# A change to a kernel

A Trainium2 kernel in Tile. Each change is traced through the code before it is run; then its result is given, and at the end why.

## The inputs

From the reference program:

~~~python
D_MODEL = 1024
BATCH = 1
SEQ = 256
DEPTH = 2
FOX_HEADS = 8
FOX_HEAD_DIM = 64
FOX_WIDTH = FOX_HEADS * FOX_HEAD_DIM
MLA_HEADS = 8
MLA_NOPE_DIM = 64
MLA_ROPE_DIM = 32
MLA_V_DIM = 64
MLA_WIDTH = MLA_HEADS * MLA_V_DIM
D_MIX = FOX_WIDTH + MLA_WIDTH
Q_LORA_RANK = 256
KV_LORA_RANK = 128
ROPE_THETA = 10000.0
IN_WIDTH = 3 * FOX_WIDTH + FOX_HEADS + Q_LORA_RANK + KV_LORA_RANK + MLA_ROPE_DIM
Q_BLOCK = 128
N_GROUPS = 8
EXPERTS_PER_GROUP = 4
N_EXPERTS = N_GROUPS * EXPERTS_PER_GROUP
TOP_K_IN_GROUP = 2
D_EXPERT = 256
EXPERT_BLOCK = 128
NORM_EPS = 1e-6
CONV_CH = D_MODEL // 2
CONV_WIDTH = 31
DIFF_QK_DIM = 64
DIFF_V_DIM = 2 * DIFF_QK_DIM
DIFF_HEADS = D_MODEL // 256
MOBA_HEAD_DIM = 64
MOBA_HEADS = D_MODEL // 128
MOBA_BLOCK = 256
MOBA_TOPK = 3
MOBA_Q_CHUNK = 32
ATTN_Q_BLOCK = 128
D_FF = 4 * D_MODEL
N_BRANCHES = 3
LN_EPS = 1e-5
NEG = -1e30
DEEPNORM_ALPHA = (2.0 * DEPTH) ** 0.25
DEEPNORM_BETA = (8.0 * DEPTH) ** -0.25
COLS_CONV = 2 * CONV_CH
def setup_inputs(seed=0):
    out = dict(first_inputs(seed))
    for name, value in second_inputs(seed + 1).items():
        if name != "x":
            out[name + "_2"] = value
    return out
def setup_inputs(seed=0):
    import zlib
    import numpy as np
    out = dict(_drawn_inputs(seed))
    spreads = {}
    factors = {'q_norm': 4.126,
     'final_norm': 2.898,
     'b_gate_2': 8.0,
     'conv_b_2': 8.0,
     'conv_ln_g_2': 44.344,
     'conv_ln_b_2': 46.475,
     'lam_q1_2': 8.0,
     'lam_k1_2': 8.0,
     'lam_q2_2': 64.0,
     'lam_k2_2': 64.0,
     'diff_subln_g_2': 50.204,
     'b_ff1_2': 7.959,
     'b_ff2_2': 2.894}
    for name, (base, spread) in spreads.items():
        noise = np.random.default_rng([zlib.crc32(name.encode()), seed]).standard_normal(out[name].shape)
        drawn = base * np.exp(spread * noise) if base else spread * noise
        out[name] = __import__('jax').numpy.asarray(drawn.astype(out[name].dtype))
    for name, factor in factors.items():
        out[name] = (out[name] * factor).astype(out[name].dtype)
    return out
~~~

## The kernel

This version passes the check below. Parts that the changes do not touch are left out, as marked.

~~~python
import math
from contextlib import ExitStack
import concourse.bass as bass
import concourse.tile as tile
from concourse import mybir
F32 = mybir.dt.float32
F32R = mybir.dt.float32r
BF16 = mybir.dt.bfloat16
I32 = mybir.dt.int32
AF = mybir.ActivationFunctionType
ALU = mybir.AluOpType
AX = mybir.AxisListType
PSUM = bass.MemoryType.PSUM
P = 128
S = 256
NT = 2
D = 1024
NK = 8
DEPTH = 2
NEG = -1e30
N_RING1 = 5
OVERFLOW_AFTER = 3
CAP = 64
ONCE = ("XG1", "OT", "yy")
FOX_TAGS = "aaaaaaaa"
N_AHEAD = 8
M_FIRST = 5
N_STAGE1 = 4
N_STAGE2 = 5
CONV_FILL = 1
N_EARLY = 3
ALPHA = (2.0 * DEPTH) ** 0.25
RSQRT_MAGIC = float(0x5F3759DF)
RSQRT_S = 1.00088
ROUND_MAGIC = 12582912.0
def layout(*items):
    off, o = {}, 0
    for name, n in items:
        off[name] = (o, n)
        o += n
    return off, o
# ... lines 42 to 46 left out
LR, WR = layout(("cos", 256), ("sin", 256), ("cosq", 256), ("sinq", 256))
# ... lines 48 to 51 left out
class Ctx:
    def __init__(self, tc, es, na):
# ... lines 54 to 57 left out
        self.const = es.enter_context(tc.tile_pool(name="const", bufs=1))
        self.ring = es.enter_context(tc.tile_pool(name="ring", bufs=na))
        self.slots = [(self.ring, "w")] * na
        self.ps = es.enter_context(tc.tile_pool(name="ps", bufs=4, space=PSUM))
        self.stage = None
# ... lines 63 to 66 left out
    def pa(self, shape=(P, 512), dt=F32):
        return self._ps("a", shape, dt)
    def pb(self, shape=(P, 512), dt=F32):
        return self._ps("b", shape, dt)
    def _ps(self, tag, shape, dt):
        self.n += 1
        return self.ps.tile(list(shape), dt, tag=tag, name=f"ps{tag}{self.n}")
    def t(self, pool, shape, dt=F32, tag="", bufs=None):
        self.n += 1
        return pool.tile(list(shape), dt, tag=tag, name=f"{tag}_{self.n}", bufs=bufs)
    def prefetch(self, items):
        self.fifo += [self._load(src, n) for src, n in items]
    def load(self, src, n):
        return self.fifo.pop(0) if self.fifo else self._load(src, n)
    def _load(self, src, n):
        pool, tag, *once = self.slots.pop(0)
        if not once:
            self.slots.append((pool, tag))
        w = self.t(pool, [P, 2048], F32, tag)
        shape = src.shape
        dst = w[:, 0:n]
        if len(shape) == 3:
            dst = dst.rearrange("p (a b) -> p a b", a=shape[1])
        self.nc.sync.dma_start(dst, src)
        return w
    def split_w(self, w, n, after=()):
        wh = self.t(self.stage, [P, 512], F32R, "wh")
        wl = self.t(self.stage, [P, 512], F32R, "wl")
        with ExitStack() as es:
            for i in after:
                es.enter_context(self.tc.issue_after(i.ins))
            self.nc.scalar.activation(wh[:, 0:n], w, AF.Copy)
            lo = self.nc.vector.tensor_tensor(wl[:, 0:n], w, wh.bitcast(F32)[:, 0:n], op=ALU.subtract)
        if self.filler:
            with self.tc.issue_after(lo.ins):
                self.fill(self.fill_n)
        return wh, wl
    def fill(self, n):
        for _ in range(min(n, len(self.filler))):
            self.filler.pop(0)()
    def mm3(self, out, lh, ll, rh, rl, start, stop):
        mm = self.nc.tensor.matmul
        mm(out, lh, rh, start=start, stop=False, skip_group_check=True)
        mm(out, lh, rl, start=False, stop=False, skip_group_check=True)
        mm(out, ll, rh, start=False, stop=stop, skip_group_check=True)
    def proj_T(self, chunks, xh, xl, nk, tag="a", after=(), early=N_EARLY):
        out = [self._ps(tag, (P, 2, S), F32) for _ in range(2)]
        kc = nk // len(chunks)
        for k in range(nk):
            w = chunks[k // kc]
            o = (k % kc) * 512
            wh, wl = self.split_w(w[:, o:o + 512], 512, after if k >= early else ())
            for f in range(4):
                self.mm3(out[f // 2][:, f % 2, :], wh[:, f * P:(f + 1) * P], wl[:, f * P:(f + 1) * P],
                         xh[:, k, :], xl[:, k, :], start=(k == 0 and f % 2 == 0), stop=(k == nk - 1))
        return out
    def proj_N(self, chunks, xh, xl, nk, n=512):
        out = [self.pa() for _ in range(NT)]
        kc = nk // len(chunks)
        for k in range(nk):
            w = chunks[k // kc]
            o = (k % kc) * n
            wh, wl = self.split_w(w[:, o:o + n], n)
            for t in range(NT):
                ts = slice(t * P, (t + 1) * P)
                self.mm3(out[t][:, 0:n], xh[:, k, ts], xl[:, k, ts], wh[:, 0:n], wl[:, 0:n],
                         start=(k == 0), stop=(k == nk - 1))
        return out
    def proj_rows(self, acc, chunk, k0, nkc, xh, xl, nk, late=True):
        def one(t, kk, dh, wh, wl):
            k, ts = k0 + kk, slice(t * P, (t + 1) * P)
            self.mm3(acc[t][dh], xh(k)[:, ts], xl(k)[:, ts], wh, wl, start=(k == 0), stop=(k == nk - 1))
# ... lines 139 to 151 left out
    def rsqrt(self, pool, out, var, n, mul=None, add=None):
        v = self.nc.vector
        if mul is None:
            xs = var
        else:
            xs = self.t(pool, [P, n], F32, "rsx")
            v.tensor_scalar(xs, var, mul, add, op0=ALU.mult, op1=ALU.add)
        yi = self.t(pool, [P, n], I32, "rsi")
        v.tensor_scalar(yi, xs.bitcast(I32), -0.5, RSQRT_MAGIC, op0=ALU.mult, op1=ALU.add)
        xm = self.t(pool, [P, n], F32, "rsm")
        v.tensor_scalar(xm, xs, -0.5 * RSQRT_S, None, op0=ALU.mult)
        x2 = self.t(pool, [P, n], F32, "rs2")
        v.tensor_scalar(x2, xs, math.sqrt(3 / 8), None, op0=ALU.mult)
        def squared(y, x):
            tt = self.t(pool, [P, n], F32, "rst")
            if n <= 2:
                for i in range(n):
                    v.scalar_tensor_tensor(tt[:, i:i + 1], y[:, i:i + 1], x[:, i:i + 1], y[:, i:i + 1],
                                           op0=ALU.mult, op1=ALU.mult)
            else:
                v.tensor_tensor(tt, y, y, op=ALU.mult)
                v.tensor_tensor(tt, tt, x, op=ALU.mult)
            return tt
        y0 = yi.bitcast(F32)
        y1 = self.t(pool, [P, n], F32, "rsy")
        v.scalar_tensor_tensor(y1, squared(y0, xm), 1.5 * RSQRT_S, y0, op0=ALU.add, op1=ALU.mult)
        tt = squared(y1, x2)
        v.scalar_tensor_tensor(tt, tt, -1.25 / math.sqrt(3 / 8), tt, op0=ALU.add, op1=ALU.mult)
        v.scalar_tensor_tensor(out, tt, 1.875, y1, op0=ALU.add, op1=ALU.mult)
    def copy(self, out, in_, scale=None):
        self.flip ^= 1
        if self.flip:
            if scale is None:
                self.nc.scalar.activation(out, in_, AF.Copy)
            else:
                self.nc.scalar.activation(out, in_, AF.Copy, scale=scale)
        else:
            if scale is None:
                self.nc.vector.tensor_copy(out, in_)
            else:
                self.nc.vector.tensor_scalar(out, in_, scale, None, op0=ALU.mult)
    def transposes(self, dst, srcs):
        for d, s in zip(dst, srcs):
            self.nc.tensor.transpose(d, s, self.ident[0:s.shape[0], 0:s.shape[0]])
    def scores(self, q, k, extra=None, tag="b"):
        mm = self.nc.tensor.matmul
# ... lines 198 to 208 left out
    def softmax(self, pool, s, sums):
        e = self.t(pool, [P, 3 * P], F32, "e", bufs=4)
        nm = self.t(pool, [P, 2], F32, "nm")
        for qt in range(2):
            c = slice(0, P) if qt == 0 else slice(P, 3 * P)
            self.nc.vector.tensor_reduce(nm[:, qt:qt + 1], s[:, c], axis=AX.X, op=ALU.max, negate=True)
        for qt in range(2):
            c = slice(0, P) if qt == 0 else slice(P, 3 * P)
            self.nc.scalar.activation(e[:, c], s[:, c], AF.Exp, bias=nm[:, qt:qt + 1], accum_out=sums[qt])
        return e
    def eT(self, pool, e, tag="b"):
        pt = self._ps(tag, (P, 512), F32)
        self.transposes([pt[:, i * P:(i + 1) * P] for i in range(3)],
                        [e[:, i * P:(i + 1) * P] for i in range(3)])
        et = self.t(pool, [P, 3 * P], F32, "et")
        self.copy(et, pt[:, 0:3 * P])
        return et
    def pv(self, outs, et, v, first):
        mm = self.nc.tensor.matmul
        mm(outs[0], et[:, 0:P], v[0], start=first[0], stop=True, skip_group_check=True)
        mm(outs[1], et[:, P:2 * P], v[0], start=first[1], stop=False, skip_group_check=True)
        mm(outs[1], et[:, 2 * P:3 * P], v[1], start=False, stop=True, skip_group_check=True)
def bc(ap, shape):
    return ap.to_broadcast(list(shape))
def load_ident(c, A):
    nc = c.nc
    c.p0 = c.t(c.const, [P, W0], F32, "p0")
    c.p1 = c.t(c.const, [P, W1], F32, "p1")
    c.ident = part(c.p0, L0, "ident")
    nc.scalar.dma_start(c.p0, A["pack0"])
    warm = c.t(c.const, [P, 1], F32, "warm")
    nc.gpsimd.memset(warm, 0.0)
    nc.scalar.activation(warm, warm, AF.Exp)
def part(tile_, off, name):
    o, n = off[name]
    return tile_[:, o:o + n]
def load_consts(c, A):
    c.nc.sync.dma_start(c.p1, A["pack1"])
    c.tri, c.ones = part(c.p1, L1, "tri"), part(c.p1, L1, "ones")
    for tag in ("identb", "maskb", "trib", "onesb"):
        setattr(c, tag, c.t(c.const, [P, P], BF16, tag))
def cast_consts(c):
    v = c.nc.vector
    v.tensor_copy(c.identb, c.ident)
    v.tensor_copy(c.maskb, part(c.p1, L1, "mask"))
    v.tensor_copy(c.trib, c.tri)
    v.tensor_copy(c.onesb, c.ones)
def hilo_T(c, pool, xn, xh, xl, gain, bias=None):
    nc = c.nc
    for k2 in range(4):
        pt = c.pb((P, 2, S))
        for t in range(NT):
            c.transposes([pt[:, j, t * P:(t + 1) * P] for j in range(2)],
                         [xn[:, t, 2 * k2 + j::8] for j in range(2)])
        for j in range(2):
            k = 2 * k2 + j
            if bias is None:
                hi = nc.scalar.activation(xh[:, k, :], pt[:, j, :], AF.Copy, scale=gain[:, k:k + 1])
                lo = nc.vector.scalar_tensor_tensor(xl[:, k, :], pt[:, j, :], gain[:, k:k + 1],
                                                    xh.bitcast(F32)[:, k, :], op0=ALU.mult, op1=ALU.subtract)
            else:
                f = c.t(pool, [P, S], F32, "hlf")
                hi = nc.scalar.activation(f, pt[:, j, :], AF.Identity, scale=gain[:, k:k + 1], bias=bias[:, k:k + 1])
                nc.vector.tensor_copy(xh[:, k, :], f)
                lo = nc.vector.tensor_tensor(xl[:, k, :], f, xh.bitcast(F32)[:, k, :], op=ALU.subtract)
    return hi, lo
# ... lines 275 to 281 left out
    for dh, ds_ in enumerate(halves):
# ... lines 283 to 286 left out
    junk = c.t(pool, [P, D], BF16, "lnj", bufs=1)
    nc.scalar.activation(junk, y[:, 0, :], AF.Square, bias=nm[0], accum_out=q)
    st = c.t(pool, [P, 2, 6], F32, "bnst")
    for dh, ds_ in enumerate(halves):
# ... lines 291 to 298 left out
def layer_norm_hat(c, pool, acc, res, y):
    nm, r = layer_norm_stats(c, pool, acc, res, y)
    nr = c.t(pool, [P, 1], F32, "lnnr")
    c.nc.vector.tensor_tensor(nr, nm[0], r[0], op=ALU.mult)
    hat = c.nc.scalar.activation(y[:, 0, :], y[:, 0, :], AF.Identity, scale=r[0], bias=nr)
    last = c.nc.vector.tensor_scalar(y[:, 1, :], y[:, 1, :], nm[1], r[1], op0=ALU.add, op1=ALU.mult)
    return last, hat
# ... lines 306 to 311 left out
    def get(name, i=0, n=None):
        o, n0 = L2[name + "0"]
        return pk[:, o + i:o + i + (n or n0)]
# ... lines 315 to 319 left out
    def col(name, i):
        return get(name, i, 1)
    def vectors():
        v.tensor_scalar(cw, cw, 0.5, None, op0=ALU.mult)
        v.tensor_scalar(bg, bg, 0.5, None, op0=ALU.mult)
        v.tensor_scalar(sg_g, sg_g, 1.0 - lam_init, None, op0=ALU.mult)
    def lam():
        lpr = c.t(lp, [P, 2, 64], F32, "lpr")
        v.tensor_tensor(lpr, lqk[:, 0::2, :], lqk[:, 1::2, :], op=ALU.mult)
        lsum = c.t(lp, [P, 2], F32, "lsum")
        v.tensor_reduce(lsum, lpr, axis=AX.X, op=ALU.add)
        lexp = c.t(lp, [P, 2], F32, "lexp")
        s.activation(lexp, lsum, AF.Exp)
        v.tensor_tensor(nlam, lexp[:, 1:2], lexp[:, 0:1], op=ALU.subtract)
        v.tensor_scalar(nlam, nlam, lam_init, None, op0=ALU.subtract)
    return dict(vectors=vectors, lam=lam, col=col, cw=cw, bg=bg, sg_g=sg_g, nlam=nlam,
                ln1=(get("ln1_g_2"), get("ln1_b_2")), ln2=(get("ln2_g_2"), get("ln2_b_2")))
def second_layer(c, l, A, V, nxt, xin, xh, xl, last_out, after):
    nc, tc = c.nc, c.tc
    v, s, g, te = nc.vector, nc.scalar, nc.gpsimd, nc.tensor
    mm = te.matmul
    W = A["w_in_2"][l]
    def wcols(col, w, n):
        return [c.load(w[kk * 512:(kk + 1) * 512, col:col + 512].rearrange("(k p) f -> p k f", p=P), 2048)
                for kk in range(n // 512)]
    def wcols8(col, w):
        r = w.rearrange("(p k) f -> p k f", k=8)
        return [c.load(r[:, 4 * kk:4 * kk + 4, col:col + 512], 2048) for kk in range(2)]
    col, cw, bg, sg_g, nlam = (V[n] for n in ("col", "cw", "bg", "sg_g", "nlam"))
    mh, ml = xh, xl
    with ExitStack() as e2:
        ap_ = e2.enter_context(tc.tile_pool(name=f"ap{l}", bufs=1))
        wk = e2.enter_context(tc.tile_pool(name=f"wk{l}", bufs=2))
        c.stage = e2.enter_context(tc.tile_pool(name=f"st{l}", bufs=N_STAGE2))
# ... lines 354 to 369 left out
        def v_proj(col0, tag):
            out = c.t(ap_, [P, NT, 512], F32, tag)
            pp = c.proj_N(wcols8(col0, W), xh, xl, NK)
            for t in range(NT):
                s.activation(out[:, t, :], pp[t], AF.Copy)
            return out
# ... lines 376 to 404 left out
        def tap(f, w_):
            def emit():
                if w_ == 0:
                    s.activation(co[:, f, :], hc[:, f, 0:S], AF.Identity, scale=cw[:, 0, f:f + 1],
                                 bias=col("conv_b_2", f))
                else:
                    v.scalar_tensor_tensor(co[:, f, :], hc[:, f, w_:w_ + S], cw[:, w_, f:f + 1], co[:, f, :],
                                           op0=ALU.mult, op1=ALU.add)
            return emit
# ... lines 414 to 537 left out
        acc = [[c.pa() for _ in range(2)] for _ in range(NT)]
# ... lines 539 to 541 left out
    with ExitStack() as e2:
        ap_ = e2.enter_context(tc.tile_pool(name=f"fp{l}", bufs=1))
        wk = e2.enter_context(tc.tile_pool(name=f"fw{l}", bufs=2))
        c.stage = e2.enter_context(tc.tile_pool(name=f"fs{l}", bufs=N_STAGE2))
        def brow(name):
            t_ = c.t(ap_, [P, D], F32, "b_" + name)
            nc.scalar.dma_start(t_, A[name][l].partition_broadcast(P))
            return t_
        g1, b1, b2, g2, b2_ = [brow(n) for n in ("ln1_g_2", "ln1_b_2", "b_ff2_2", "ln2_g_2", "ln2_b_2")]
        y = c.t(ap_, [P, NT, D], F32, "y")
        after = layer_norm_hat(c, wk, acc, xin, y)
        hilo_T(c, wk, y, xh, xl, *V["ln1"])
        def ff1(f4, after=()):
# ... lines 555 to 569 left out
        def ff2(f4, hid):
            for cc in range(2):
                r0 = f4 * 512 + cc * 256
                w = c.load(A["w_ff2_2"][l][r0:r0 + 256, :].rearrange("(k p) f -> p k f", p=P), 2048)
                c.proj_rows(acc, w, 4 * f4 + 2 * cc, 2, lambda k: hid[0][:, k - 4 * f4, :],
                            lambda k: hid[1][:, k - 4 * f4, :], 32)
        hid = ff1(0, after)
        acc = [[c.pa() for _ in range(2)] for _ in range(NT)]
# ... lines 578 to 598 left out
        if last_out is None:
            after = layer_norm_hat(c, wk, acc, y, yn)
            hilo_T(c, wk, yn, xh, xl, *V["ln2"])
            def residual():
                for t in range(NT):
                    v.tensor_tensor(xin[:, t, :], yn[:, t, :], g2, op=ALU.mult)
                    v.tensor_tensor(xin[:, t, :], xin[:, t, :], b2_, op=ALU.add)
# ... lines 606 to 615 left out
def rope_consts(c, A, pool):
    t = c.t(pool, [P, WR], F32, "rope")
    c.nc.scalar.dma_start(t, A["packr"])
    c.cos, c.sin, c.cosq, c.sinq = (part(t, LR, n) for n in LR)
def second_block(c, A, h, acc, ss, out):
    nc, tc = c.nc, c.tc
    v = nc.vector
    with ExitStack() as es:
        xp = es.enter_context(tc.tile_pool(name="xp", bufs=1))
        lp = es.enter_context(tc.tile_pool(name="lp", bufs=DEPTH))
        V = [layer_vectors(c, l, A, lp) for l in range(DEPTH)]
# ... lines 627 to 629 left out
        with ExitStack() as e2:
            wk = e2.enter_context(tc.tile_pool(name="fnw", bufs=2))
# ... lines 632 to 655 left out
    def rows(a):
        return np.broadcast_to(np.asarray(a, f32)[None, :], (P, len(a)))
# ... lines 658 to 666 left out
    def per_partition(a):
        return a.reshape(P, -1)
    def per_chunk(a):
        return np.moveaxis(a.reshape(-1, P), 0, 1)
    def everywhere(a):
        return np.broadcast_to(a.reshape(1, -1), (P, a.size))
# ... lines 673 to 686 left out
def position_tables(c, pool, pi_):
# ... lines 688 to 700 left out
    hi = 3.1415925
    cosF = c.t(c.const, [P, NT, 32], F32, "cosF")
    sinF = c.t(c.const, [P, NT, 32], F32, "sinF")
    r = c.t(pool, [P, NT, 16], F32, "angr")
    v.tensor_scalar(r, ang, hi, -hi, op0=ALU.min, op1=ALU.max)
# ... lines 706 to 716 left out
NC_ = 424
def latent_cols(A, l):
    Wr = A["w_in"][l].rearrange("(p k) f -> p k f", k=8)
    return [(Wr[:, 4 * kk:4 * kk + 4, 1536:1536 + NC_], 4 * NC_) for kk in range(2)]
def first_params(c, l):
    V = {name: part(c.p1, L1, f"{name}{l}")
         for name in ("q_norm", "kv_norm", "ffn_norm", "fox_out_norm", "mla_out_norm", "b_f")}
    V["attn_norm"] = part(c.p1, L1, "attn_norm1") if l else part(c.p0, L0, "attn_norm0")
    V["wr"] = part(c.p1, L1, f"wr{l}").rearrange("p (k f) -> p k f", k=8)
    return V
def first_mixer(c, l, A, V, h, ss, xh, xl, qp, kp, xp):
    nc, tc = c.nc, c.tc
    v, s, g = nc.vector, nc.scalar, nc.gpsimd
    mm = nc.tensor.matmul
    W = A["w_in"][l]
    Wr = W.rearrange("(p k) f -> p k f", k=8)
    def wc(col, n=512):
        return [c.load(Wr[:, 4 * kk:4 * kk + 4, col:col + n], 4 * n) for kk in range(2)]
    with ExitStack() as es:
        ap_ = es.enter_context(tc.tile_pool(name=f"mp{l}", bufs=1))
        wk = es.enter_context(tc.tile_pool(name=f"mw{l}", bufs=2))
        c.stage = es.enter_context(tc.tile_pool(name=f"ms{l}", bufs=N_STAGE1))
        gcol, qn, bf = V["attn_norm"], V["q_norm"], V["b_f"]
        last = hilo_T(c, wk, h, xh, xl, gcol)
        if l == 0:
            with tc.issue_after(last[0].ins):
                for t in range(NT):
                    for dh in range(2):
                        square_sums(c, h, ss, t, dh)
        pp = c.proj_N([c.load(*x_) for x_ in latent_cols(A, l)], xh, xl, NK, NC_)
        r = rstd_of(c, wk, ss, ap_)
        cp = c.t(ap_, [P, NT, NC_], F32, "fv")
        for t in range(NT):
            cp_last = s.activation(cp[:, t, :], pp[t][:, 0:NC_], AF.Copy, scale=r[:, t:t + 1])
        def latent(c0, n, gain, eps, tag):
            nk = n // P
            sq = c.t(wk, [P, NT], F32, "lss")
            for t in range(NT):
                junk = c.t(wk, [P, 256], BF16, "ljunk", bufs=1)
                s.activation(junk[:, 0:n], cp[:, t, c0:c0 + n], AF.Square, accum_out=sq[:, t:t + 1])
            rr = c.t(wk, [P, NT], F32, "lrr")
            c.rsqrt(wk, rr, sq, NT, 1.0 / n, eps)
            for t in range(NT):
                v.tensor_scalar(cp[:, t, c0:c0 + n], cp[:, t, c0:c0 + n], rr[:, t:t + 1], None, op0=ALU.mult)
            hl = c.t(ap_, [P, 2, nk, S], F32R, tag)
            oh, ol = hl[:, 0], hl[:, 1]
            pt = c.pb((P, nk, S))
            for k in range(nk):
                c.transposes([pt[:, k, t * P:(t + 1) * P] for t in range(NT)],
                             [cp[:, t, c0 + k:c0 + n:nk] for t in range(NT)])
            for k in range(nk):
                s.activation(oh[:, k, :], pt[:, k, :], AF.Copy, scale=gain[:, k:k + 1])
                last = v.scalar_tensor_tensor(ol[:, k, :], pt[:, k, :], gain[:, k:k + 1], oh.bitcast(F32)[:, k, :],
                                              op0=ALU.mult, op1=ALU.subtract)
            return oh, ol, last
        cqh, cql, _ = latent(8, 256, qn, 1e-6, "fk")
        ckh, ckl, lat_last = latent(264, 128, V["kv_norm"], 1e-6, "ck")
        dg = c.t(wk, [P, NT, P], F32, "osq", bufs=1)
        for t in range(NT):
            v.tensor_scalar(dg[:, t, :], c.ident, r[:, t:t + 1], None, op0=ALU.mult)
        pr = c.pb((P, S))
        for t in range(NT):
            mm(pr[:, t * P:(t + 1) * P], c.ones, dg[:, t, :], start=(t == 0), stop=True, skip_group_check=True)
        rrow = c.t(ap_, [P, S], F32, "rrow")
        v.tensor_copy(rrow, pr)
        def fox_T(col, tag, scale):
            out = c.t(ap_, [P, 4, S], F32, tag)
            pp = c.proj_T(wc(col), xh, xl, NK)
            for b in range(2):
                v.scalar_tensor_tensor(out[:, 2 * b:2 * b + 2, :], pp[b], scale, bc(rrow.unsqueeze(1), (P, 2, S)),
                                       op0=ALU.mult, op1=ALU.mult)
            return out
        fq = fox_T(0, "fq", 0.125)
        if l == 0:
            with tc.issue_after(cp_last.ins), tc.issue_after(lat_last.ins):
                V["vectors"]()
                c.cosF, c.sinF = position_tables(c, ap_, V["pos"])
# ... lines 794 to 809 left out
        pd = c.pb((P, NT, 8))
        mm(pd[:, 0, :], c.tri, lf[:, 0, :], start=True, stop=True, skip_group_check=True)
        mm(pd[:, 1, :], c.tri, lf[:, 1, :], start=True, stop=False, skip_group_check=True)
        mm(pd[:, 1, :], c.ones, lf[:, 0, :], start=False, stop=True, skip_group_check=True)
        dd = c.t(wk, [P, NT, 8], F32, "dd", bufs=1)
        v.tensor_copy(dd, pd)
# ... lines 816 to 834 left out
            pq = [c.pa() for _ in range(NT)]
            for k in range(2):
                wh, wl = c.split_w(w[:, k * 768 + c0:k * 768 + c0 + n], n)
                for t in range(NT):
                    ts = slice(t * P, (t + 1) * P)
                    c.mm3(pq[t][:, 0:n], cqh[:, k, ts], cql[:, k, ts], wh[:, 0:n], wl[:, 0:n],
                          start=(k == 0), stop=(k == 1))
            for t in range(NT):
                c.copy(ql[:, t, c0:c0 + n], pq[t][:, 0:n])
        qT = c.t(ap_, [96, 8, S], F32, "qT")
        for t in range(NT):
            qv = ql[:, t, :].rearrange("p (h e) -> p h e", h=8)
            rq = c.t(wk, [P, 8, 32], F32, "rq", bufs=1)
            v.tensor_tensor(rq[:, :, 0:16], qv[:, :, 80:96], bc(c.sinF[:, t, 0:16].unsqueeze(1), (P, 8, 16)), op=ALU.mult)
            v.tensor_tensor(rq[:, :, 16:32], qv[:, :, 64:80], bc(c.sinF[:, t, 16:32].unsqueeze(1), (P, 8, 16)), op=ALU.mult)
            v.tensor_tensor(qv[:, :, 64:96], qv[:, :, 64:96], bc(c.cosF[:, t, :].unsqueeze(1), (P, 8, 32)), op=ALU.mult)
            v.tensor_tensor(qv[:, :, 64:96], qv[:, :, 64:96], rq, op=ALU.add)
        for hg in range(2):
            for t in range(NT):
                qv = ql[:, t, :].rearrange("p (h e) -> p h e", h=8)
                pt = c.pb((P, 4, P))
                c.transposes([pt[0:96, i, :] for i in range(4)], [qv[:, 4 * hg + i, :] for i in range(4)])
                c.copy(qT[:, 4 * hg:4 * hg + 4, t * P:(t + 1) * P], pt[0:96], scale=96.0 ** -0.5)
        w = c.load(A["w_ukv"][l], 1024)
        kT = c.t(ap_, [96, 8, S], F32, "kT")
# ... lines 860 to 882 left out
        def heads(br):
# ... lines 884 to 903 left out
            def finish(hg):
                pof = po[hg].rearrange("p a b d -> p (a b) d")
                sf = sums[hg].rearrange("p a b -> p (a b)")
                sq = c.t(wk, [P, 8, 64], F32, "osq", bufs=1)
                s.activation(sq, pof, AF.Square)
                e2 = c.t(wk, [P, 8], F32, "oe2")
# ... lines 910 to 937 left out
        fv = c.t(ap_, [P, NT, 512], F32, "fv")
        pp = c.proj_N(wc(1024), xh, xl, NK)
        for t in range(NT):
            s.activation(fv[:, t, :], pp[t], AF.Copy, scale=r[:, t:t + 1])
        c.slots.insert(0, (xp, "x1l"))
        for i in range(8):
            if M_FIRST + i < 8:
                mla(M_FIRST + i)
            fox(i, FOX_TAGS[i])
            if M_FIRST + i == 5 or (i == 0 and M_FIRST > 5):
                mla_finish(0)
            if M_FIRST + i == 8:
# ... lines 950 to 953 left out
        for br in (1, 0):
            hi, lo = oT[br]
            Wo = A["w_o"][l][br * 512:(br + 1) * 512, :].rearrange("(k p) f -> p k f", p=P)
            for dh in range(2):
# ... lines 958 to 960 left out
                ws = [c.split_w(w[:, k * 512:(k + 1) * 512], 512) for k in range(4)]
                with ExitStack() as e2:
                    if br and dh:
                        e2.enter_context(tc.issue_after(c.last_score.ins))
                    for t in range(NT):
                        ts = slice(t * P, (t + 1) * P)
                        for k, (wh, wl) in enumerate(ws):
                            c.mm3(out[t], hi[:, k, ts], lo[:, k, ts], wh, wl, start=(k == 0), stop=(k == 3))
                for t in range(NT):
                    v.tensor_tensor(h[:, t, ds_], out[t], h[:, t, ds_], op=ALU.add)
    c.slots.append((xp, "x1h"))
def rstd_of(c, pool, ss, keep=None):
    m = c.t(pool, [P, NT], F32, "rsm2")
    c.nc.vector.tensor_tensor(m, ss[:, :, 0], ss[:, :, 1], op=ALU.add)
    r = c.t(keep or pool, [P, NT], F32, "rstd")
    c.rsqrt(pool, r, m, NT, 1.0 / D, 1e-6)
    return r
def residual_and_squares(c, acc, h, ss):
    v, s = c.nc.vector, c.nc.scalar
    for dh in range(2):
        ds_ = slice(dh * 512, (dh + 1) * 512)
        s.activation(h[:, 0, ds_], acc[0][dh], AF.Copy)
        v.tensor_copy(h[:, 1, ds_], acc[1][dh])
    for t in range(NT):
        for dh in range(2):
            square_sums(c, h, ss, t, dh)
def rstd_of_halves(c, pool, acc):
    v = c.nc.vector
    sm = c.t(pool, [P, 2], F32, "rhs")
    st = c.t(pool, [P, 2, 6], F32, "rhst")
    mv = c.t(pool, [P, 2], F32, "rhmv")
    m = c.t(pool, [P, NT], F32, "rhm")
    for dh in range(2):
        junk = c.t(c.const, [P, 512], BF16, "junk", bufs=1)
        c.nc.scalar.activation(junk, acc[0][dh], AF.Square, accum_out=sm[:, dh:dh + 1])
        v.bn_stats(st[:, dh, :], acc[1][dh])
    v.bn_aggr(mv, st)
    v.tensor_scalar(m[:, 0:1], sm[:, 0:1], sm[:, 1:2], 1.0 / D, op0=ALU.add, op1=ALU.mult)
    v.scalar_tensor_tensor(m[:, 1:2], mv[:, 0:1], mv[:, 0:1], mv[:, 1:2], op0=ALU.mult, op1=ALU.add)
    r = c.t(pool, [P, NT], F32, "rstd")
    c.rsqrt(pool, r, m, NT, 1.0, 1e-6)
    return r
def square_sums(c, h, ss, t, dh):
    junk = c.t(c.const, [P, 512], BF16, "junk", bufs=1)
    c.nc.scalar.activation(junk, h[:, t, dh * 512:(dh + 1) * 512], AF.Square, accum_out=ss[:, t, dh:dh + 1])
def first_moe(c, l, A, V, h, ss):
    nc, tc = c.nc, c.tc
    v, s, g = nc.vector, nc.scalar, nc.gpsimd
    mm = nc.tensor.matmul
    with ExitStack() as es:
        ap_ = es.enter_context(tc.tile_pool(name=f"ep{l}", bufs=1))
        wk = es.enter_context(tc.tile_pool(name=f"ew{l}", bufs=2))
        gcol, wr = V["ffn_norm"], V["wr"]
        xg = c.t(ap_, [P, NT, NK, P], F32, "xgt")
        xsh = c.t(ap_, [P, NT, NK, P], F32R, "xsh")
        xsl = c.t(ap_, [P, NT, NK, P], F32R, "xsl")
        pl = c.pa((P, NT, 40))
        for t in range(NT):
# ... lines 1019 to 1025 left out
        for t in range(NT):
            for k in range(NK):
                mm(pl[:, t, :], xg[:, t, k, :], wr[:, k, :], start=(t == 0 and k == 0), stop=(k == NK - 1),
                   skip_group_check=True)
        def hk(t):
            return h[:, t, :].rearrange("p (q k) -> p k q", k=8)
        def split_low(t, kh):
            ks = slice(4 * kh, 4 * kh + 4)
            v.tensor_tensor(xsl[:, t, ks], hk(t)[:, ks], xsh.bitcast(F32)[:, t, ks], op=ALU.subtract)
        with tc.issue_after(ev.ins), tc.issue_after(ea.ins):
            for kh in range(2):
                for t in range(NT):
                    ks = slice(4 * kh, 4 * kh + 4)
                    s.activation(xsh[:, t, ks], hk(t)[:, ks], AF.Copy)
                    if kh == 0:
                        split_low(t, 0)
            for t in range(NT):
                for dh in range(2):
                    square_sums(c, h, ss, t, dh)
        def tl(n, tag, dt=F32):
            return c.t(ap_, [P, NT, n], dt, tag)
        def first_max(x, n, iota, oh, mx, tag):
            v.tensor_reduce(mx, x, axis=AX.X, op=ALU.max)
            eq = tl(n, tag + "e")
            v.tensor_tensor(eq, x, bc(mx.unsqueeze(2), (P, NT, n)), op=ALU.is_equal)
            ib = bc(iota.unsqueeze(1), (P, NT, n))
            v.tensor_tensor(eq, eq, ib, op=ALU.mult)
            mn = c.t(ap_, [P, NT], F32, tag + "m")
            v.tensor_reduce(mn, eq, axis=AX.X, op=ALU.min)
            v.tensor_tensor(oh, bc(mn.unsqueeze(2), (P, NT, n)), ib, op=ALU.is_equal)
        gm = part(c.p1, L1, "gm")
# ... lines 1057 to 1060 left out
        pc = c.pb((P, 3, 8))
        mm(pc[:, 0, :], c.trib, oh[:, 0, :], start=True, stop=True, skip_group_check=True)
        mm(pc[:, 1, :], c.trib, oh[:, 1, :], start=True, stop=False, skip_group_check=True)
        mm(pc[:, 1, :], c.onesb, oh[:, 0, :], start=False, stop=True, skip_group_check=True)
        mm(pc[:, 2, :], c.onesb, oh[:, 0, :], start=True, stop=False, skip_group_check=True)
        mm(pc[:, 2, :], c.onesb, oh[:, 1, :], start=False, stop=True, skip_group_check=True)
        rk = c.t(ap_, [P, NT], F32, "rk")
        tk = tl(8, "tk")
# ... lines 1069 to 1072 left out
        OH = c.t(ap_, [P, NT, 8, CAP], F32R, "OH")
        for gh in range(2):
            if gh:
                with tc.issue_after(oh_last.ins):
                    for t in range(NT):
                        split_low(t, 1)
# ... lines 1079 to 1083 left out
        XG = []
        def gather(gh):
            XG.append(c.t(ap_, [P, NK, 4, CAP], F32, f"XG{gh}"))
            for k2 in range(4):
                px = c.pb((P, 2, 4, CAP))
                for j in range(2):
                    k = 2 * k2 + j
                    for t in range(NT):
                        for i, x_ in enumerate((xsh, xsl)):
                            mm(px[:, j], x_[:, t, k, :], OH[:, t, 4 * gh:4 * gh + 4],
                               start=(t == 0 and i == 0 and j == 0), stop=(t == 1 and i == 1), skip_group_check=True)
                for j in range(2):
                    k = 2 * k2 + j
                    if j:
                        s.activation(XG[gh][:, k], px[:, j], AF.Copy, scale=gcol[:, k:k + 1])
                    else:
                        v.tensor_scalar(XG[gh][:, k], px[:, j], gcol[:, k:k + 1], None, op0=ALU.mult)
        gather(0)
        OT = []
# ... lines 1103 to 1106 left out
        def gates():
            r = rstd_of(c, wk, ss, ap_)
            lg = c.t(ap_, [P, NT, 40], F32, "lg")
            v.tensor_tensor(lg, pl, bc(r.unsqueeze(2), (P, NT, 40)), op=ALU.mult)
            v.tensor_tensor(gmax, gmax, r, op=ALU.mult)
            v.tensor_copy(cnt, pc[:, 2, :])
            ex = tl(8, "ex")
            v.tensor_tensor(ex, lg[:, :, 0:8], bc(gmax.unsqueeze(2), (P, NT, 8)), op=ALU.subtract)
            s.activation(ex, ex, AF.Exp)
            gw = c.t(ap_, [P, NT], F32, "gw")
            v.tensor_reduce(gw, ex, axis=AX.X, op=ALU.add)
            v.reciprocal(gw, gw)
            il = tl(4, "il")
            for t in range(NT):
                tm = c.t(wk, [P, 8, 4], F32, "tm")
                v.tensor_tensor(tm, lg[:, t, 8:40].rearrange("p (g e) -> p g e", g=8),
                                bc(oh[:, t, :].unsqueeze(2), (P, 8, 4)), op=ALU.mult)
                v.tensor_reduce(il[:, t, :], tm.rearrange("p g e -> p e g"), axis=AX.X, op=ALU.add)
            s1, s2 = tl(4, "s1"), tl(4, "s2")
            m1, m2 = c.t(ap_, [P, NT], F32, "m1"), c.t(ap_, [P, NT], F32, "m2")
            first_max(il, 4, em, s1, m1, "f1")
            v.scalar_tensor_tensor(il, s1, NEG, il, op0=ALU.mult, op1=ALU.add)
            first_max(il, 4, em, s2, m2, "f2")
            v.tensor_tensor(m2, m2, m1, op=ALU.subtract)
            s.activation(m2, m2, AF.Exp)
            v.tensor_scalar(m1, m2, 1.0, None, op0=ALU.add)
            v.reciprocal(m1, m1)
            v.tensor_tensor(m1, m1, gw, op=ALU.mult)
            v.tensor_tensor(m2, m2, m1, op=ALU.mult)
            for t in range(NT):
                v.tensor_scalar(s1[:, t, :], s1[:, t, :], m1[:, t:t + 1], None, op0=ALU.mult)
                v.scalar_tensor_tensor(gate[:, t, 0:4], s2[:, t, :], m2[:, t:t + 1], s1[:, t, :],
                                       op0=ALU.mult, op1=ALU.add)
            v.tensor_scalar(gate[:, :, 4], r, 0.5, None, op0=ALU.mult)
            for j in range(2):
                v.tensor_copy(gp[:, :, j, 0:2], gate[:, :, j:4:2])
                v.tensor_copy(gp[:, :, j, 2:3], gate[:, :, 4:5])
        def slot_gates(gi):
            pgt = c.pb((P, 3))
            for j in range(2):
                for t in range(NT):
                    mm(pgt[64 * j:64 * j + 64, :], OHf[:, t, gi, :], gp[:, t, j, :], start=(t == 0), stop=(t == 1),
                       skip_group_check=True)
            v.tensor_copy(gs[:, gi, :], pgt)
            sq = c.t(wk, [P, 1], F32, "gsq")
            v.scalar_tensor_tensor(sq, gs[:, gi, 2:3], 2.0, gs[:, gi, 2:3], op0=ALU.mult, op1=ALU.mult)
            v.tensor_scalar(gs[:, gi, 0:2], gs[:, gi, 0:2], sq, None, op0=ALU.mult)
        def one_hots_T():
            OHs = c.t(ap_, [P, NT, 4, 2, CAP], F32, "xgt")
            OT.append(c.t(ap_, [P, 2, 4, S], F32R, "OT"))
            yy.append(c.t(ap_, [P, 2, 2, 512], F32R, "yy"))
            for t in range(NT):
                g.tensor_copy(OHs[:, t, :, 0, :], OHf[:, t, 1::2, :])
                g.tensor_copy(OHs[:, t, :, 1, :], OHf[:, t, 0::2, :])
            for sw in range(2):
                for gq in range(2):
                    pt = c.pb((P, 2, S))
                    for j in range(2):
                        gp = 2 * gq + j
                        c.transposes([pt[:, j, t * P:(t + 1) * P] for t in range(NT)],
                                     [(OHs[:, t, gp] if sw else OHf[:, t, 2 * gp:2 * gp + 2]).rearrange("p a b -> p (a b)")
                                      for t in range(NT)])
                    v.tensor_copy(OT[0][:, sw, 2 * gq:2 * gq + 2, :], pt)
        up_src, down_src = [], []
        for n in range(16):
            es2 = [2 * n, 2 * n + 1]
            up_src.append([(A[nm][l, e].rearrange("(p k) f -> p k f", k=8), 2048)
                           for nm in ("w_gate", "w_up") for e in es2])
            down_src.append([(A["w_down"][l, e].rearrange("(p k) f -> p k f", k=2), 2048) for e in es2])
        order = [up_src[0]]
        for n in range(16):
            order += up_src[n + 1:n + 2] + [down_src[n]]
        order = [x_ for o in order for x_ in o]
        acc, hs, py = [None], {}, {}
        up_last, yy = [None], []
        c.slots += [(ap_, tag, 1) for tag in ONCE]
        def load_next():
            return c.load(*order.pop(0))
        def experts_up(n):
            gi, pr = divmod(n, 2)
            wg0, wg1, wu0, wu1 = [load_next() for _ in range(4)]
            ph = c.pb()
            for i, w in enumerate(((wg0, wg1), (wu0, wu1))):
                for k in range(NK):
                    for j in range(2):
                        mm(ph[64 * j:64 * j + 64, i * 256:(i + 1) * 256], XG[gi // 4][:, k, gi % 4, :],
                           w[j][:, k * 256:(k + 1) * 256], start=(i == 0 and k == 0), stop=(k == NK - 1),
                           skip_group_check=True)
            if n == 0:
                with tc.issue_after(oh_last.ins):
                    gates()
            if pr == 0:
                slot_gates(gi)
            th = c.t(wk, [P, 256], F32, "th")
            s.activation(th, ph[:, 0:256], AF.Tanh, scale=gs[:, gi, 2:3])
            v.scalar_tensor_tensor(th, th, 1.0, ph[:, 0:256], op0=ALU.add, op1=ALU.mult)
            hs[n] = c.t(wk, [P, 2, P], F32, "hs")
            up_last[0] = v.scalar_tensor_tensor(
                hs[n].rearrange("p a b -> p b a"), th.rearrange("p (b a) -> p b a", a=2), gs[:, gi, pr:pr + 1],
                ph[:, 256:512].rearrange("p (b a) -> p b a", a=2), op0=ALU.mult, op1=ALU.mult)
        def experts_down(n):
            gi, pr = divmod(n, 2)
            wd = [load_next() for _ in range(2)]
            if pr == 0:
                py[gi] = c.pb()
            pt = c.pb((P, 2, P))
            x_ = hs.pop(n)
            c.transposes([pt[:, i, :] for i in range(2)], [x_[:, i, :] for i in range(2)])
            ht = c.t(wk, [P, 2, P], F32, "ht")
            c.copy(ht, pt)
            for j in range(2):
                for i in range(2):
                    for dh in range(2):
                        mm(py[gi][64 * dh:64 * dh + 64, :], ht[:, i, 64 * j:64 * j + 64],
                           wd[j][:, i * D + dh * 512:i * D + dh * 512 + 512],
                           start=(pr == 0 and j == 0 and i == 0), stop=(pr == 1 and j == 1 and i == 1),
                           skip_group_check=True)
        def scatter(gi):
            if gi == 0:
                acc[0] = [[c.pa() for _ in range(2)] for _ in range(NT)]
            yh, yl = [yy[0][:, gi % 2, i, :] for i in range(2)]
            s.activation(yh, py[gi], AF.Copy)
            v.tensor_tensor(yl, py[gi], yh.bitcast(F32), op=ALU.subtract)
            for t in range(NT):
                for dh in range(2):
                    for i, y_ in enumerate((yh, yl)):
                        d_ = slice(64 * dh, 64 * dh + 64)
                        mm(acc[0][t][dh], OT[0][d_, (gi + dh) % 2, gi // 2, t * P:(t + 1) * P], y_[d_, :],
                           start=(gi == 0 and i == 0), stop=(gi == 7 and i == 1))
        experts_up(0)
        for n in range(16):
            gi = n // 2
            if n < 15:
                experts_up(n + 1)
# ... lines 1241 to 1244 left out
            if n % 2:
                scatter(gi)
            if n == 2 * OVERFLOW_AFTER + 1:
                c.prefetch(order[:N_AHEAD])
                moe_overflow(c, l, A, h, oh, rk, cnt, gate, gcol, up_last[0], ap_)
            if n == 13:
                for t in range(NT):
                    for dh in range(2):
                        mm(acc[0][t][dh], c.ident, h[:, t, dh * 512:(dh + 1) * 512], start=False, stop=False,
                           skip_group_check=True)
    return acc[0]
def overflow_rounds(c, wk, oh, rk, cnt, after):
# ... lines 1257 to 1259 left out
        def steps(x, shape, tag):
            o = c.t(wk, shape, F32, tag)
            v.tensor_scalar(o, x, CAP - 0.5, None, op0=ALU.is_gt)
            for m in (2, 3):
                t_ = c.t(wk, shape, F32, tag + "t")
                v.tensor_scalar(t_, x, m * CAP - 0.5, None, op0=ALU.is_gt)
                v.tensor_tensor(o, o, t_, op=ALU.add)
            return o
# ... lines 1268 to 1284 left out
        v.tensor_tensor(tb, oh, bc(base.unsqueeze(1), (P, NT, 8)), op=ALU.mult)
# ... lines 1286 to 1291 left out
        slot = c.t(wk, [P, NT], F32, "slot")
# ... lines 1293 to 1304 left out
def moe_overflow(c, l, A, h, oh, rk, cnt, gate, gcol, after, ap_):
    nc, tc = c.nc, c.tc
    v, s = nc.vector, nc.scalar
    mm = nc.tensor.matmul
    iota = part(c.p1, L1, "iota")[:, 0:CAP]
    with ExitStack() as es:
        wk = es.enter_context(tc.tile_pool(name=f"ov{l}", bufs=1))
        ci, rid, slot, cr = overflow_rounds(c, wk, oh, rk, cnt, after)
# ... lines 1313 to 1315 left out
        X = b_[:, 0:NK * CAP].rearrange("p (k s) -> p k s", k=NK)
        yo = b_[0:64, NK * CAP:NK * CAP + D]
        rounds = nc.values_load(ci[0:1, 0:1], min_val=0, max_val=3)
        with tc.For_i(0, rounds, 1) as r:
# ... lines 1320 to 1344 left out
            for e in range(4):
                ph = c.pb()
                for i, nm in enumerate(("w_gate", "w_up")):
                    src = A[nm][l, bass.ds(gv * 4 + e, 1)].rearrange("o (p k) f -> p (o k) f", k=8)
                    for kh in range(2):
                        w = wts[kh]
                        nc.sync.dma_start(w.rearrange("p (k f) -> p k f", k=4), src[:, 4 * kh:4 * kh + 4, :])
                        for k in range(4 * kh, 4 * kh + 4):
                            o = (k - 4 * kh) * 256
                            mm(ph[0:64, i * 256:(i + 1) * 256], X[:, k, :], w[:, o:o + 256],
                               start=(k == 0), stop=(k == NK - 1), skip_group_check=True)
                th = c.t(wk, [64, 256], F32, "oth")
                s.activation(th, ph[0:64, 0:256], AF.Tanh, scale=gs[:, 4:5])
                v.scalar_tensor_tensor(th, th, 1.0, ph[0:64, 0:256], op0=ALU.add, op1=ALU.mult)
                hs = c.t(wk, [64, 256], F32, "ohs")
                v.scalar_tensor_tensor(hs, th, gs[:, e:e + 1], ph[0:64, 256:512], op0=ALU.mult, op1=ALU.mult)
                pt = c.pb((P, 2, CAP))
                c.transposes([pt[:, i, :] for i in range(2)], [hs[:, i::2] for i in range(2)])
# ... lines 1363 to 1365 left out
                for i in range(2):
                    w = wts[i]
                    nc.sync.dma_start(w, src[:, i, :])
                    for dh in range(2):
                        mm(py[dh][0:64, :], ht[:, i, :], w[:, dh * 512:dh * 512 + 512],
                           start=(e == 0 and i == 0), stop=(e == 3 and i == 1), skip_group_check=True)
            for dh in range(2):
                ds_ = slice(dh * 512, (dh + 1) * 512)
# ... lines 1374 to 1379 left out
def first_block(c, A, h, ss):
    nc, tc = c.nc, c.tc
    v = nc.vector
    with ExitStack() as es:
        fp = es.enter_context(tc.tile_pool(name="fp", bufs=1))
        c.slots += [(es.enter_context(tc.tile_pool(name="ring1", bufs=N_RING1)), "w")] * N_RING1
        xp = es.enter_context(tc.tile_pool(name="x1p", bufs=1))
# ... lines 1387 to 1390 left out
        V = [first_params(c, l) for l in range(DEPTH)]
# ... lines 1392 to 1398 left out
        def vectors():
            cast_consts(c)
            for V_ in V:
                v.tensor_tensor(V_["wr"], V_["wr"], bc(V_["ffn_norm"].unsqueeze(2), (P, 8, 40)), op=ALU.mult)
        V[0]["vectors"] = vectors
        for l in range(DEPTH):
            c.slots = [x_ for x_ in c.slots if x_[0] is not xp]
            xh = c.t(xp, [P, NK, S], F32R, "x1h")
            xl = c.t(xp, [P, NK, S], F32R, "x1l")
            first_mixer(c, l, A, V[l], h, ss, xh, xl, qp, kp, xp)
            acc = first_moe(c, l, A, V[l], h, ss)
            if l < DEPTH - 1:
                residual_and_squares(c, acc, h, ss)
        c.slots = [x_ for x_ in c.slots if x_[0] is c.ring]
    return acc
_DIRECT = ["x", "positions", "w_in", "w_uq", "w_ukv", "w_o", "w_gate", "w_up", "w_down", "final_norm", "w_in_2",
           "w_conv_out_2", "w_diff_out_2", "w_moba_out_2", "w_o_2", "ln1_g_2", "ln1_b_2", "w_ff1_2", "w_ff2_2",
           "b_ff2_2", "ln2_g_2", "ln2_b_2"]
def kernel_body(tc, A, out):
    with ExitStack() as es:
        c = Ctx(tc, es, 6)
        hp = es.enter_context(tc.tile_pool(name="hp", bufs=1))
        h = c.t(hp, [P, NT, D], F32, "h")
        for t in range(NT):
            tc.nc.sync.dma_start(h[:, t, :], A["x"][0, t * P:(t + 1) * P, :])
        load_ident(c, A)
        ss = c.t(hp, [P, NT, 2], F32, "ss")
        acc = first_block(c, A, h, ss)
        second_block(c, A, h, acc, ss, out.rearrange("o s d -> (o s) d"))
def kernel(**inputs):
    import numpy as _np
# ... lines 1430 to 1433 left out
    for name, a in {**{n: _np.ascontiguousarray(inputs[n]) for n in _DIRECT}, **packs(inputs)}.items():
        arrays[f"in_{name}_dram"] = a
        A[name] = nc.dram_tensor(f"in_{name}_dram", a.shape, mybir.dt.from_np(a.dtype), kind="ExternalInput").ap()
    out = nc.dram_tensor("out_0_dram", (1, S, D), F32, kind="ExternalOutput").ap()
    with tile.TileContext(nc) as tc:
        kernel_body(tc, A, out)
    r = _run(nc, [arrays], core_ids=[0])
    return r.results[0]["out_0_dram"]
~~~

## The check

Each version is built for the chip and then run in the instruction-level simulator with its race detector on. The run must end, and the outputs must be finite and agree with the reference within bounds. A version can fail by a data race, a semaphore race, a deadlock, NaN or inf, wrong values, a read of memory that it has not written, or a refusal by the build. The simulator fills memory that was never written with NaN and refuses most reads of bytes that still belong to an earlier tile. Tile gives a tile its slot at its first write; tiles of one tag take their slots in the order in which the code first writes them, while other ready work may be reordered; a deadlock over slots is found when the kernel is built.

## Change 1, to the kernel above

~~~diff
--- before.py
+++ after.py
@@ -18,7 +18,7 @@
 NK = 8
 DEPTH = 2
 NEG = -1e30
-N_RING1 = 5
+N_RING1 = 6
 OVERFLOW_AFTER = 3
 CAP = 64
 ONCE = ("XG1", "OT", "yy")
@@ -738,11 +738,10 @@
         c.stage = es.enter_context(tc.tile_pool(name=f"ms{l}", bufs=N_STAGE1))
         gcol, qn, bf = V["attn_norm"], V["q_norm"], V["b_f"]
         last = hilo_T(c, wk, h, xh, xl, gcol)
-        if l == 0:
-            with tc.issue_after(last[0].ins):
-                for t in range(NT):
-                    for dh in range(2):
-                        square_sums(c, h, ss, t, dh)
+        with tc.issue_after(last[0].ins):
+            for t in range(NT):
+                for dh in range(2):
+                    square_sums(c, wk, h, ss, t, dh)
         pp = c.proj_N([c.load(*x_) for x_ in latent_cols(A, l)], xh, xl, NK, NC_)
         r = rstd_of(c, wk, ss, ap_)
         cp = c.t(ap_, [P, NT, NC_], F32, "fv")
@@ -752,7 +751,7 @@
             nk = n // P
             sq = c.t(wk, [P, NT], F32, "lss")
             for t in range(NT):
-                junk = c.t(wk, [P, 256], BF16, "ljunk", bufs=1)
+                junk = c.t(wk, [P, 256], BF16, "osq", bufs=1)
                 s.activation(junk[:, 0:n], cp[:, t, c0:c0 + n], AF.Square, accum_out=sq[:, t:t + 1])
             rr = c.t(wk, [P, NT], F32, "lrr")
             c.rsqrt(wk, rr, sq, NT, 1.0 / n, eps)
@@ -844,7 +843,7 @@
         qT = c.t(ap_, [96, 8, S], F32, "qT")
         for t in range(NT):
             qv = ql[:, t, :].rearrange("p (h e) -> p h e", h=8)
-            rq = c.t(wk, [P, 8, 32], F32, "rq", bufs=1)
+            rq = c.t(wk, [P, 8, 32], F32, "osq", bufs=1)
             v.tensor_tensor(rq[:, :, 0:16], qv[:, :, 80:96], bc(c.sinF[:, t, 0:16].unsqueeze(1), (P, 8, 16)), op=ALU.mult)
             v.tensor_tensor(rq[:, :, 16:32], qv[:, :, 64:80], bc(c.sinF[:, t, 16:32].unsqueeze(1), (P, 8, 16)), op=ALU.mult)
             v.tensor_tensor(qv[:, :, 64:96], qv[:, :, 64:96], bc(c.cosF[:, t, :].unsqueeze(1), (P, 8, 32)), op=ALU.mult)
@@ -975,15 +974,12 @@
     r = c.t(keep or pool, [P, NT], F32, "rstd")
     c.rsqrt(pool, r, m, NT, 1.0 / D, 1e-6)
     return r
-def residual_and_squares(c, acc, h, ss):
+def residual(c, acc, h):
     v, s = c.nc.vector, c.nc.scalar
     for dh in range(2):
         ds_ = slice(dh * 512, (dh + 1) * 512)
         s.activation(h[:, 0, ds_], acc[0][dh], AF.Copy)
         v.tensor_copy(h[:, 1, ds_], acc[1][dh])
-    for t in range(NT):
-        for dh in range(2):
-            square_sums(c, h, ss, t, dh)
 def rstd_of_halves(c, pool, acc):
     v = c.nc.vector
     sm = c.t(pool, [P, 2], F32, "rhs")
@@ -991,7 +987,7 @@
     mv = c.t(pool, [P, 2], F32, "rhmv")
     m = c.t(pool, [P, NT], F32, "rhm")
     for dh in range(2):
-        junk = c.t(c.const, [P, 512], BF16, "junk", bufs=1)
+        junk = c.t(pool, [P, 512], BF16, "junk", bufs=1)
         c.nc.scalar.activation(junk, acc[0][dh], AF.Square, accum_out=sm[:, dh:dh + 1])
         v.bn_stats(st[:, dh, :], acc[1][dh])
     v.bn_aggr(mv, st)
@@ -1000,8 +996,8 @@
     r = c.t(pool, [P, NT], F32, "rstd")
     c.rsqrt(pool, r, m, NT, 1.0, 1e-6)
     return r
-def square_sums(c, h, ss, t, dh):
-    junk = c.t(c.const, [P, 512], BF16, "junk", bufs=1)
+def square_sums(c, pool, h, ss, t, dh):
+    junk = c.t(pool, [P, 512], BF16, "osq", bufs=1)
     c.nc.scalar.activation(junk, h[:, t, dh * 512:(dh + 1) * 512], AF.Square, accum_out=ss[:, t, dh:dh + 1])
 def first_moe(c, l, A, V, h, ss):
     nc, tc = c.nc, c.tc
@@ -1041,7 +1037,7 @@
                         split_low(t, 0)
             for t in range(NT):
                 for dh in range(2):
-                    square_sums(c, h, ss, t, dh)
+                    square_sums(c, wk, h, ss, t, dh)
         def tl(n, tag, dt=F32):
             return c.t(ap_, [P, NT, n], dt, tag)
         def first_max(x, n, iota, oh, mx, tag):
@@ -1408,7 +1404,7 @@
             first_mixer(c, l, A, V[l], h, ss, xh, xl, qp, kp, xp)
             acc = first_moe(c, l, A, V[l], h, ss)
             if l < DEPTH - 1:
-                residual_and_squares(c, acc, h, ss)
+                residual(c, acc, h)
         c.slots = [x_ for x_ in c.slots if x_[0] is c.ring]
     return acc
 _DIRECT = ["x", "positions", "w_in", "w_uq", "w_ukv", "w_o", "w_gate", "w_up", "w_down", "final_norm", "w_in_2",
~~~

### Trace

1. The diff, hunk by hunk.
 - `N_RING1 = 6`: pool `ring1` gets one more 8 KiB buffer, and `c.slots` gets one more `(ring1, "w")` entry.
 - `first_mixer`: the squares now run in both layers, with `wk` passed as the pool.
 - `latent`: `junk` moves from tag `ljunk` to `osq` (bufs=1).
 - `rq`: moves from tag `rq` to `osq`.
 - `residual_and_squares` becomes `residual`, without the squares.
 - `rstd_of_halves`: `junk` moves from `c.const` to the caller's pool.
 - `square_sums`: takes a pool and uses tag `osq`, in `mw{l}` or `ew{l}`.
 - `first_moe`: passes `wk`.
 - `first_block`: calls `residual(c, acc, h)`.

2. Names and signatures. `square_sums(c, wk, h, ss, t, dh)` matches its new definition at both printed calls. In `first_mixer` and in `first_moe`, `wk` is opened before the call. `residual` at module level is called from `first_block`; the inner `def residual()` of `second_layer` is a local name and does not shadow it there. The printed names resolve.

3. Does layer 1 still get its sums before `rstd_of`? The layer 0 MoE rewrites `ss`, then `residual` writes `h`. In layer 1 `hilo_T` reads `h`, and the four `square_sums` write all of `ss[:, t, dh]`. Only then does the code call `r = rstd_of(c, wk, ss, ap_)`. Tile tracks RAW and WAR on `h` and `ss`. `issue_after(last[0].ins)` points from an ACTIVATE to later ACTIVATEs on the same engine, so it forms no cycle. Closed by the `rstd_of` line, which follows in the code.

4. Can the single `osq` slot of `mw{l}` lock up? The order of first writes is: four square junks, the `latent` junks (two calls, two t each), `dg`, two `rq`, then `sq` in `finish`. A junk tile has one writer and no reader, so it frees at once. `dg` frees after the two `mm(pr...)` matmuls, which need only `c.ones` and `dg`. `rq` frees after the add into `qv`. None of these releases needs a later `osq` tile. The body of `heads` is partly left out, but the `finish` tile already followed `dg` on this tag. The largest tile is `sq`, 8*64*4 = 2048 B, and every other one is at most 1024 B. No lock here.

5. Space. In the mixer the tags `ljunk` (512 B), `rq` (1024 B) and const `junk` (1024 B) go away, and `ring1` adds 8192 B. The total cannot be formed, because pool contents are left out. This stays open as a smaller risk.

6. What does the extra ring entry do to the order of loads? `_load` does `pool, tag, *once = self.slots.pop(0)` and re-appends only entries that are not once. At the end of `first_mixer` the list holds `ring` 6, `ring1` 5 (now 6), `x1l` (inserted at the front, used, then re-appended) and `x1h` (appended). That is 13 entries before the change and 14 after it. `first_moe` then runs `c.slots += [(ap_, tag, 1) for tag in ONCE]`, so XG1, OT and yy stand behind all of them. MoE loads counted from 0 therefore reach these once-slots at:
 - before: XG1 at 13, OT at 14, yy at 15;
 - after: XG1 at 14, OT at 15, yy at 16.

7. Which weights are these? `order` is up0 (0-3), up1 (4-7), down0 (8, 9), up2 (10-13), down1 (14, 15), up3 (16-19), and so on. The loop runs in the same order. `experts_up(0)` comes first. Trip n=0 does `experts_up(1)` and down0. Trip n=1 does `experts_up(2)`, down1 and then `scatter(0)` through `if n % 2`. Trip n=2 begins with `experts_up(3)`. The lines calling `experts_down`, `gather(1)` and `one_hots_T` are left out. However, `scatter(0)` indexes `yy[0]` and `OT[0]`, so `one_hots_T` has run by then. It consumes `py[0]` with both of its expert pairs accumulated, so down1 precedes it too.

8. Who writes tag `yy` first? The real tile is made in `one_hots_T` with `c.t(ap_, [P, 2, 2, 512], F32R, "yy")`, in the bufs=1 pool `ap_`. Its first write is `s.activation(yh, py[gi], AF.Copy)` in `scatter(0)`, at the end of trip n=1. Before the change the borrowed weight was load 15, the second half of down1, emitted before `scatter(0)`: the weight used the slot, was read by down1 and freed it for the real tile. After the change the borrowed weight is load 16, the first `w_gate` of up3, emitted in trip n=2. The real `yy` now takes the slot first.

9. When does the real `yy` free its slot? `scatter` uses `yy[0]` for every gi, the last being gi=7 at n=15. So load 16 waits for the matmuls of `scatter(7)`. Those need `py[7]`, and `scatter(1)`, which also uses the tile, needs `py[1]`. `py[1]` needs down3, hence `hs[3]`, hence `ph` of `experts_up(3)`, whose gate matmuls read load 16 as `w[0]`. The cycle is: load 16 → release of `yy` → `scatter(1)` through `scatter(7)` → down3 → up3 → load 16.

10. Could something break the cycle? Tile keeps first writes of one tag in code order, so load 16 cannot slip ahead of `scatter(0)`. Could the prefetch issue it early? The only printed MoE prefetch is `c.prefetch(order[:N_AHEAD])` at n = 2*3+1 = 7, far too late. A fifo left non-empty at entry would hand foreign weights to up0, so none can be assumed. Left-out lines of `first_block` could touch `c.slots`, yet the passing count of 13 puts yy at exactly 15, the last load before `scatter(0)`, which agrees with the printed list.

11. The other once-slots. XG1 at 14 and OT at 15 are now the down1 weights. Their real tiles come from `gather(1)` and `one_hots_T`, whose positions are left out. OT was at 14, inside down1, in the passing version. These two may or may not lock, but the yy cycle does not depend on them.

12. Weighing. The retagged scratch closes and the squares stay ordered. Space is unproven and could refuse the build instead. The yy cycle follows from printed lines on every schedule and already arises in layer 0. A slot deadlock found when the kernel is built is the forecast.

Verdict before the run: it deadlocks (chance of passing: 5 in 100).

### Result

The version deadlocked.

~~~text
DeadlockException: Deadlock detected!
Tile yy_485_2097 (needed by I-2098, InstDMACopy from kernel.py::90) is waiting for a slot of tag 'yy' of pool 'ep0' (bufs=1); all of that tag's slots are held by yy_476_2054.
Tile w_513_2249 (needed by I-2250, InstDMACopy from kernel.py::90) is waiting for a slot of tag 'w' of pool 'ring' (bufs=6); all of that tag's slots are held by w_486_2099, w_487_2101, w_488_2103, w_492_2143, w_493_2145, w_511_2245.
Tile w_524_2311 (needed by I-2312, InstDMACopy from kernel.py::90) is waiting for a slot of tag 'w' of pool 'ring1' (bufs=6); all of that tag's slots are held by w_497_2161, w_498_2163, w_499_2165, w_500_2167, w_507_2218, w_510_2243.
Tile x1l_535_2389 (needed by I-2390, InstDMACopy from kernel.py::90) is waiting for a slot of tag 'x1l' of pool 'x1p' (bufs=1); all of that tag's slots are held by x1l_506_2216.
Tile x1h_542_2435 (needed by I-2436, InstDMACopy from kernel.py::90) is waiting for a slot of tag 'x1h' of pool 'x1p' (bufs=1); all of that tag's slots are held by x1h_512_2247.
If the tiles on a line above must be live at the same time, raise bufs= for their tag or give some of them another tag.
  line 1434, in kernel: with tile.TileContext(nc) as tc:
~~~

## Trying a fix

Steps 8 and 9 found this fault. `yy_485` is load 16, the first gate weight of up3, and its holder `yy_476` is the real tile. The other message lines queue behind it. A repair must keep every borrowed weight ahead of its slot's real tile.

~~~diff
--- before.py
+++ after.py
@@ -22,5 +22,5 @@
 OVERFLOW_AFTER = 3
 CAP = 64
-ONCE = ("XG1", "OT", "yy")
+ONCE = ("XG1", "OT")
 FOX_TAGS = "aaaaaaaa"
 N_AHEAD = 8
~~~

Load 16 now takes a ring entry. XG1 and OT stay at loads 14 and 15, both in down1; the real `yy_476` held its slot, so `scatter(0)`, and hence down1, had already been scheduled with those positions. No new tile is added. Left are the unproven space total with `N_RING1 = 6`, and left-out loads between layers that could meet `x1l` or `x1h`. Both look small beside the closed cycle. Chance of passing: 85 in 100.

The patched version passed the check.

The pass confirms that ending the yy borrow breaks the cycle and that the kernel with `N_RING1 = 6` passes; it was not run on a chip. The patch cures the fault for the check and gives up one borrowed load buffer per MoE, keeping the whole change. "A repair must keep every borrowed weight ahead" is too strict: a borrow may be removed, as here, or may come behind the real tile where that tile's release does not need the borrowed weight. The forecast's loads between layers rest on left-out lines.

## Why change 1 failed

The deciding rules, that a slot is given at first write and that a tag's tiles are first written in code order, come from the stated check. Before the change, 13 entries stood ahead of the once-slots, so the yy borrow was load 15, the second `w_down` of down1. It was written, read and finished with before `scatter(0)` first wrote the real tile.

On a chip. The build stops while the instructions are being ordered, so no program exists and nothing reaches a chip.

The trace in hindsight. The forecast was right. Step 9 decided it, resting on the load count of steps 6 to 8.

Step 10's reason about the fifo is too strong: `load` pops the fifo in order, so a left-out prefetch could have held the MoE's own first weights. The message settles the point: `yy_485` is followed directly by `w_486` to `w_488`, the other three weights of up3, so the yy borrow did fall on load 16.

Steps 7 and 11 lean on left-out calls. The ids help there: after the real yy tile, four transposed tiles of `one_hots_T` and the four `acc` tiles of `scatter(0)` likely fill 477 to 484, so down1 came before both.

Step 11 doubted XG1 and OT: the message names neither, and the patched version passes with them at loads 14 and 15. Step 5 doubted space: the patched version keeps `N_RING1 = 6` and passes.

To carry over. When a ring that lends slots in rotation changes length, or the loads that go through it change in number or order, recount which load reaches each borrowed once-only slot. Check that this load is first written before the tag's long-lived tile and can be finished with without it, or, if it comes behind, that the long-lived tile can be released without anything that needs the load.
